# A change to a kernel

A Trainium2 kernel in Tile for eight cores. Each change is traced through the code before it is run; then its result is given, and at the end why.

## The inputs

From the reference program:

~~~python
D_MODEL = 1024
BATCH = 1
SEQ = 2048
DEPTH = 1
CHUNK = 64
QBLK = 128
MIX_WIDTH = D_MODEL
DIFF_QK_DIM = 64
DIFF_V_DIM = 2 * DIFF_QK_DIM
DIFF_HEADS = (MIX_WIDTH // 2) // DIFF_V_DIM
SB_DIM = 64
SB_HEADS = (MIX_WIDTH // 2) // SB_DIM
NUM_BUCKETS = 32
MAX_DISTANCE = 128
D_FF = ((8 * D_MODEL + 3 * 256 - 1) // (3 * 256)) * 256
EPS = 1e-6
DIFF_Q_COLS = DIFF_HEADS * 2 * DIFF_QK_DIM
DIFF_V_COLS = DIFF_HEADS * DIFF_V_DIM
SB_COLS = SB_HEADS * SB_DIM
IN_COLS = 2 * DIFF_Q_COLS + DIFF_V_COLS + 3 * SB_COLS
SPLIT_POINTS = (DIFF_Q_COLS, 2 * DIFF_Q_COLS, 2 * DIFF_Q_COLS + DIFF_V_COLS,
                2 * DIFF_Q_COLS + DIFF_V_COLS + SB_COLS,
                2 * DIFF_Q_COLS + DIFF_V_COLS + 2 * SB_COLS)
kernel_name = "hymba_diffattn_stickbreaking_block"
_drawn_inputs = setup_float32
def setup_float32(seed: int = 0) -> dict:
    key = jax.random.key(0)
    ks = jax.random.split(key, 20)
    f32 = jnp.float32
    def gain(k, shape):
        return 1.0 + 0.05 * jax.random.normal(k, shape, f32)
    return {
        "x": jax.random.normal(ks[0], (BATCH, SEQ, D_MODEL), f32),
        "norm1_w": gain(ks[1], (DEPTH, D_MODEL)),
        "w_in": jax.random.normal(ks[2], (DEPTH, D_MODEL, IN_COLS), f32) * D_MODEL ** -0.5,
        "q_norm_w": gain(ks[3], (DEPTH, DIFF_QK_DIM)),
        "k_norm_w": gain(ks[4], (DEPTH, DIFF_QK_DIM)),
        "lambda_q1": 0.1 * jax.random.normal(ks[5], (DEPTH, DIFF_QK_DIM), f32),
        "lambda_k1": 0.1 * jax.random.normal(ks[6], (DEPTH, DIFF_QK_DIM), f32),
        "lambda_q2": 0.1 * jax.random.normal(ks[7], (DEPTH, DIFF_QK_DIM), f32),
        "lambda_k2": 0.1 * jax.random.normal(ks[8], (DEPTH, DIFF_QK_DIM), f32),
        "diff_out_norm_w": gain(ks[9], (DEPTH, DIFF_V_DIM)),
        "sb_out_norm_w": gain(ks[10], (DEPTH, SB_DIM)),
        "w_out": jax.random.normal(ks[11], (DEPTH, MIX_WIDTH, D_MODEL), f32) * MIX_WIDTH ** -0.5,
        "norm2_w": gain(ks[12], (DEPTH, D_MODEL)),
        "w_gate": jax.random.normal(ks[13], (DEPTH, D_MODEL, D_FF), f32) * D_MODEL ** -0.5,
        "w_up": jax.random.normal(ks[14], (DEPTH, D_MODEL, D_FF), f32) * D_MODEL ** -0.5,
        "w_down": jax.random.normal(ks[15], (DEPTH, D_FF, D_MODEL), f32) * D_FF ** -0.5,
        "rel_bias": 0.5 * jax.random.normal(ks[16], (NUM_BUCKETS, DIFF_HEADS), f32),
    }
def setup_float32(seed=0):
    import zlib
    import numpy as np
    out = dict(_drawn_inputs(seed))
    spreads = {}
    factors = {'lambda_q1': 8.0, 'lambda_k2': 3.289}
    for name, (base, spread) in spreads.items():
        noise = np.random.default_rng([zlib.crc32(name.encode()), seed]).standard_normal(out[name].shape)
        drawn = base * np.exp(spread * noise) if base else spread * noise
        out[name] = __import__('jax').numpy.asarray(drawn.astype(out[name].dtype))
    for name, factor in factors.items():
        out[name] = (out[name] * factor).astype(out[name].dtype)
    return out
def setup_inputs():
    return {k: jnp.asarray(v).astype(jnp.bfloat16) for k, v in setup_float32(0).items()}
~~~

## The kernel

This version passes the check below. Parts that the changes do not touch are left out, as marked.

~~~python
import numpy as np
import concourse.bass as bass
import concourse.tile as tile
from concourse import mybir
from concourse.kernels.custom_comms.mesh import (
    tile_mesh_allgather_device,
    tile_mesh_alltoall_device,
)
AF = mybir.ActivationFunctionType
ALU = mybir.AluOpType
AX = mybir.AxisListType
BF = mybir.dt.bfloat16
F32 = mybir.dt.float32
GROUPS = [list(range(8))]
EPS = 1e-6
NEG = -30000.0
DEBUG = True
def input_shard_spec():
    return {"rel_bias": (None, ("core_a", "core_b"))}
def _bucket(rel):
    nb, max_exact, max_distance = 16, 8, 128
    ret = (rel > 0).astype(np.int64) * nb
    n = np.abs(rel)
    nf = np.maximum(n, 1).astype(np.float32)
    large = max_exact + (
        np.log(nf / np.float32(max_exact))
        / np.float32(np.log(max_distance / max_exact))
        * np.float32(nb - max_exact)
    ).astype(np.int64)
    large = np.minimum(large, nb - 1)
    return ret + np.where(n < max_exact, n, large)
def _constants():
    import ml_dtypes
    bf = ml_dtypes.bfloat16
    ident = np.eye(128, dtype=np.float32)
    rev = ident[:, ::-1]
    p = np.arange(128)
    k = 127 - np.arange(128)
    sbmask = np.where(k[None, :] >= p[:, None], NEG, 0.0)
    cst = np.concatenate([ident, rev, sbmask], axis=1).astype(bf)
    s = np.arange(384)
    onehot = (_bucket(127 - s)[None, :] == np.arange(32)[:, None]).astype(bf)
    comp = np.repeat((np.arange(8) % 2)[:, None], 128, axis=1).astype(np.float32)
    return cst, onehot, comp
class Plan:
    ENGINES = ("PE", "ACT", "DVE", "POOL", "SP", "NONE")
    def __init__(self, slots, t0=0.0):
        self.slots = {k: [t0] * n for k, n in slots.items()}
        self.tasks = []
        self.t0 = t0
        self.holders = {}
    def add(self, eng, cost, fn, deps=(), prio=0.0, acq=(), rel=(), lat=0.0, after=0.0):
        t = {
            "eng": eng, "cost": cost, "fn": fn, "deps": [d for d in deps if d is not None],
            "prio": (prio, len(self.tasks)), "acq": acq, "rel": rel, "lat": lat, "after": after,
            "end": None,
        }
        self.tasks.append(t)
        return t
    def run(self):
        free = {e: self.t0 for e in self.ENGINES}
        pending = list(self.tasks)
        users = {}
        for t in self.tasks:
# ... lines 65 to 68 left out
        while pending:
            best = None
            for e in self.ENGINES:
                cands = []
                for t in pending:
                    if t["eng"] != e or any(d["end"] is None for d in t["deps"]):
                        continue
                    r = max(free[e], t["after"])
                    for d in t["deps"]:
                        same = d["eng"] == e
                        gap = 0.0 if same and e == "PE" else (0.07 if same else 0.2)
                        r = max(r, d["end"] + d["lat"] + gap)
                    ok = True
                    for pool, _ in t["acq"]:
                        if not self.slots[pool]:
                            ok = False
                            break
                        r = max(r, min(self.slots[pool]))
                    if ok:
                        cands.append((r, t))
                if not cands:
                    continue
                te = min(c[0] for c in cands)
                near = [c for c in cands if c[0] <= te + 0.04]
                c = min(near, key=lambda c: c[1]["prio"])
                if best is None or c[0] < best[0]:
                    best = (c[0], c[1], e)
            if best is None:
                for t in pending[:400]:
                    if all(d["end"] is not None for d in t["deps"]):
                        print("STUCK", t["eng"], t["fn"].__qualname__[-60:], t["prio"], t["acq"])
                print("STUCK", self.slots)
            assert best is not None, "no schedulable task"
            start, t, e = best
            for pool, key in t["acq"]:
                s = self.slots[pool]
                s.remove(min(s))
            t["end"] = start + t["cost"]
            if e != "NONE":
                free[e] = t["end"]
            for r in t["rel"]:
                users[r] -= 1
                last[r] = max(last.get(r, 0.0), t["end"])
                if users[r] == 0:
                    self.slots[r[0]].append(last[r] + 0.2)
# ... lines 114 to 118 left out
    def report(self):
        import collections
        nb = int(max(t["end"] for t in self.order) / 10) + 1
        for e in self.ENGINES[:4]:
            h = [0.0] * nb
# ... lines 124 to 128 left out
        for t in self.order:
            n = t["fn"].__qualname__.split("kernel.<locals>.")[-1].split(".")[0] if t["fn"] else "gate"
            a = g.setdefault((n, t["prio"][0]), [1e9, 0])
            a[0] = min(a[0], t["end"] - t["cost"]); a[1] = max(a[1], t["end"])
        for k, v in g.items():
            print("PLAN", k, round(v[0], 1), round(v[1], 1))
def kernel(tc, ins, outs):
# ... lines 136 to 145 left out
    wvec_d = nc.dram_tensor("k_wvec", [1, 384], BF)
    from contextlib import ExitStack
    with ExitStack() as es:
        const = es.enter_context(tc.sbuf_pool(name="const", bufs=1))
        wpool = es.enter_context(tc.sbuf_pool(name="weights", bufs=1))
        pj_cm = tc.sbuf_pool(name="proj", bufs=1, side="right")
        pj = pj_cm.__enter__()
        attn_cm = tc.sbuf_pool(name="attn", bufs=1)
        work_cm = tc.sbuf_pool(name="work", bufs=3)
        small = es.enter_context(tc.sbuf_pool(name="small", bufs=4))
        attn = attn_cm.__enter__()
        work = work_cm.__enter__()
        ps_s = es.enter_context(tc.psum_pool(name="ps_s", bufs=4))
        ps_pd = es.enter_context(tc.psum_pool(name="ps_pd", bufs=1))
        ps_ps = es.enter_context(tc.psum_pool(name="ps_ps", bufs=1))
        ps_d = es.enter_context(tc.psum_pool(name="ps_d", bufs=2))
        xres = [const.tile([128, 1024], BF, name=f"x{h}") for h in range(2)]
        def load_x(h):
            nc.sync.dma_start(
                out=xres[h][:], in_=x[0, bass.ds(pid * 128 + h * 1024, 128), :]
            )
        ET = mybir.EngineType
        ENG = {ET.PE, ET.Activation, ET.DVE, ET.Pool, ET.SP}
# ... lines 169 to 171 left out
        mhalf = const.tile([128, 16], F32, name="mhalf")
        nc.vector.memset(mhalf[:], -0.5)
        warm = const.tile([128, 1], F32, name="warm")
        nc.scalar.activation(warm[:], mhalf[:, 0:1], AF.Tanh)
        cst = const.tile([128, 384], BF, name="cst")
        nc.scalar.dma_start(out=cst[:], in_=cst_d[:, :])
        ident, rev, sbmask = (cst[:, k * 128 : (k + 1) * 128] for k in range(3))
        w1t = pj.tile([128, 8], BF, name="w1t")
        nc.scalar.dma_start(out=w1t[:], in_=ins["norm1_w"][0, :].rearrange("(c p) -> p c", p=128))
        revf = pj.tile([128, 128], F32, name="revf")
        nc.scalar.dma_start(out=revf[:], in_=revf_d[:, :])
        win = pj.tile([128, 8, 448], BF, name="win")
        hd = pid // 2
# ... lines 185 to 192 left out
        ):
            nc.sync.dma_start(
                out=win[:, :, dst : dst + width], in_=wv[:, :, bass.ds(src, width)]
            )
        load_x(1)
        relb = const.tile([32, 1], BF, name="relb")
        nc.sync.dma_start(out=relb[:], in_=ins["rel_bias"][:, :])
        oneh = pj.tile([32, 384], BF, name="oneh")
        nc.sync.dma_start(out=oneh[:], in_=onehot_d[:, :])
        qkw = const.tile([64, 2], BF, name="qkw")
        nc.sync.dma_start(out=qkw[:, 0:1], in_=ins["q_norm_w"][0, :].unsqueeze(1))
        nc.sync.dma_start(out=qkw[:, 1:2], in_=ins["k_norm_w"][0, :].unsqueeze(1))
        lamv = const.tile([128, 4, 64], BF, name="lamv")
        for n, nm in enumerate(("lambda_q1", "lambda_k1", "lambda_q2", "lambda_k2")):
            nc.sync.dma_start(out=lamv[:, n, :], in_=ins[nm][0:1, :].to_broadcast([128, 64]))
        comp = const.tile([128, 1], F32, name="comp")
        nc.sync.dma_start(out=comp[:], in_=comp_d[bass.ds(pid, 1), :].rearrange("o p -> p o"))
        b15 = const.tile([128, 1], BF, name="b15")
        nc.sync.dma_start(out=b15[:], in_=ins["rel_bias"][15:16, :].to_broadcast([128, 1]))
        wsb = const.tile([128, 64], BF, name="wsb")
        nc.sync.dma_start(out=wsb[:], in_=ins["sb_out_norm_w"][0:1, :].to_broadcast([128, 64]))
        wdo = const.tile([128, 128], BF, name="wdo")
        nc.sync.dma_start(out=wdo[:], in_=ins["diff_out_norm_w"][0:1, :].to_broadcast([128, 128]))
        def scale_win(eng, dst, width):
            eng.tensor_tensor(
                out=win[:, :, dst : dst + width], in0=win[:, :, dst : dst + width],
                in1=w1t[:].unsqueeze(2).to_broadcast([128, 8, width]), op=ALU.mult,
            )
        qtd = attn.tile([128, 16, 128], BF, name="qtd")
        qts = attn.tile([128, 16, 128], BF, name="qts")
        ktd = attn.tile([128, 16, 128], BF, name="ktd")
        kt = attn.tile([128, 16, 128], BF, name="kt")
        vt = attn.tile([128, 16, 194], BF, name="vt")
        send = [attn.tile([128, 8, 192], BF, name=f"send{h}") for h in range(2)]
        NF = 3
        fac = [attn.tile([128, 514], F32, name=f"fac{n}") for n in range(NF)]
        nc.vector.memset(qtd[64:128, :, :], 0.0)
        nc.vector.memset(qts[0:64, :, :], 0.0)
        nc.gpsimd.memset(ktd[64:128, :, :], 1.0)
        nc.vector.memset(vt[:, :, 192:193], 1.0)
        for n in range(NF):
            nc.vector.memset(fac[n][:, 0:1], 1.0)
        ones1 = pj.tile([1, 1], F32, name="ones1")
        nc.vector.memset(ones1[:], 1.0)
        pieces = ((0, 0, 4), (0, 4, 8), (1, 0, 8))
        uT = [pj.tile([128, 8, (b - a) * 128], BF, name=f"uT{n}") for n, (h, a, b) in enumerate(pieces)]
        ssall = [pj.tile([1, 8, 128], F32, name=f"ssall{h}") for h in range(2)]
        rcol = const.tile([128, 16], F32, name="rcol")
        ecol = const.tile([128, 16], F32, name="ecol")
        with tc.collective(
            replica_groups=GROUPS, shared_outs=[t[:] for t in uT + ssall], sems=5
        ) as cc:
            def flip(half):
                pt = ps_s.tile([128, 8, 128], BF, name="s")
                for c in range(8):
                    nc.tensor.transpose(
                        pt[:, c, :], xres[half][:, c * 128 : (c + 1) * 128], rev
                    )
                return pt
            def cast(n, mine):
                cc.remote_dma_broadcast_einops(
                    uT[n][:], mine[:].rearrange("p c t -> p (c t)"),
                    remote_sem=cc.sems[n], repeat="R p f -> S p R f",
                )
            def square(half):
                sqj = pj.tile([128, 1024], BF, name="sqj")
                ss = small.tile([128, 1], F32, name="ss1")
                nc.scalar.activation(sqj[:], xres[half][:], AF.Square, accum_out=ss[:])
                return ss
            def row(half, ss):
                prow = ps_d.tile([128, 512], F32, name="pd")
                nc.tensor.matmul(prow[0:1, 0:128], lhsT=ss[:], rhs=revf[:], start=True, stop=True)
                srow = pj.tile([1, 128], F32, name="srow", bufs=2)
                nc.vector.tensor_copy(srow[:], prow[0:1, 0:128])
                cc.remote_dma_broadcast_einops(
                    ssall[half][:], srow[:], remote_sem=cc.sems[3 + half],
                    repeat="R p f -> S p R f",
                )
            mines = [
                pj.tile([128, c1 - c0, 128], BF, name=f"mine{n}")
                for n, (h, c0, c1) in enumerate(pieces)
            ]
            pt = flip(0)
            nc.vector.tensor_copy(mines[0][:], pt[:, 0:4, :])
            nc.scalar.copy(mines[1][:], pt[:, 4:8, :])
            cast(0, mines[0])
            cast(1, mines[1])
            scale_win(nc.vector, 0, 64)
            scale_win(nc.gpsimd, 64, 64)
            scale_win(nc.vector, 128, 64)
            ss = square(0)
            row(0, ss)
            scale_win(nc.gpsimd, 192, 64)
            scale_win(nc.vector, 256, 64)
            scale_win(nc.vector, 320, 128)
            pt = flip(1)
            nc.vector.tensor_copy(mines[2][:, 0:4, :], pt[:, 0:4, :])
            nc.scalar.copy(mines[2][:, 4:8, :], pt[:, 4:8, :])
            cast(2, mines[2])
            ss = square(1)
            row(1, ss)
            for n in range(3):
                cc.wait_inc(cc.sems[n], 16, acquire=[uT[n][:]])
            for half in range(2):
                cc.wait_inc(cc.sems[3 + half], 16, acquire=[ssall[half][:]])
        qkf = const.tile([64, 2], F32, name="qkf")
        wqk = const.tile([64, 1], F32, name="wqk")
        lprod = const.tile([128, 2, 64], F32, name="lprod")
        lsum = const.tile([128, 2], F32, name="lsum")
        lexp = const.tile([128, 2], F32, name="lexp")
        lam1 = const.tile([128, 1], F32, name="lam1")
        coef = const.tile([128, 1], F32, name="coef")
        wdf = const.tile([128, 128], F32, name="wdf")
        wrow = pj.tile([1, 384], BF, name="wrow")
        tb = const.tile([128, 256], BF, name="tb")
        b15f = const.tile([128, 1], F32, name="b15f")
        K = {}
        def k_wqk():
            nc.vector.tensor_copy(qkf[:], qkw[:])
            nc.vector.tensor_scalar(
                out=wqk[:], in0=qkf[:, 0:1], scalar1=qkf[:, 1:2], scalar2=0.125,
                op0=ALU.mult, op1=ALU.mult,
            )
        def k_lam():
            lv = lamv[:].rearrange("p (g t) d -> p g t d", t=2)
            nc.vector.tensor_mul(lprod[:], lv[:, :, 0, :], lv[:, :, 1, :])
            nc.vector.tensor_reduce(out=lsum[:], in_=lprod[:], axis=AX.X, op=ALU.add)
        def k_exp():
            nc.scalar.activation(lexp[:], lsum[:], AF.Exp)
        def k_coef():
            nc.vector.tensor_scalar(
                out=lam1[:], in0=lexp[:, 0:1], scalar1=lexp[:, 1:2], scalar2=1.0 + (0.8 - 0.6),
                op0=ALU.subtract, op1=ALU.add,
            )
            nc.vector.tensor_scalar(
                out=coef[:], in0=lam1[:], scalar1=comp[:], scalar2=-1.0,
                op0=ALU.mult, op1=ALU.mult,
            )
            nc.vector.tensor_scalar(
                out=coef[:], in0=coef[:], scalar1=1.0, scalar2=None, op0=ALU.add
            )
            nc.vector.tensor_scalar(
                out=wdf[:], in0=wdo[:], scalar1=1.0 - (0.8 - 0.6), scalar2=None, op0=ALU.mult
            )
            nc.vector.tensor_copy(b15f[:], b15[:])
        def k_bias():
            K["pw"] = ps_s.tile([128, 512], F32, name="s")
            nc.tensor.matmul(
                K["pw"][0:1, 0:384], lhsT=relb[:], rhs=oneh[:], start=True, stop=True
            )
        def k_row():
            nc.vector.tensor_copy(wrow[:], K["pw"][0:1, 0:384])
        def k_hankel():
            nc.sync.dma_start(out=wvec_d[:, :], in_=wrow[:])
            wap = wvec_d[:, :]
            hank = bass.AP(tensor=wap.tensor, offset=wap.offset, ap=[[1, 128], [1, 256]])
            nc.sync.dma_start(out=tb[:], in_=hank)
        def k_mask():
            nc.vector.memset(tb[0:64, 0:64], NEG)
        RS = {}
        def row_sums(half):
            pc = RS[half] = ps_s.tile([128, 512], F32, name="s")
            for m in range(8):
                nc.tensor.matmul(
                    pc[:, m : m + 1],
                    lhsT=ssall[half][0:1, m, :],
                    rhs=ones1[:], start=True, stop=True,
                )
        def row_ms(half):
            sl = slice(half * 8, half * 8 + 8)
            pc = RS[half]
            ms = RS[half, "m"] = small.tile([128, 8], F32, name="ms_x")
            nc.vector.tensor_scalar(
                out=ms[:], in0=pc[:, 0:8], scalar1=1.0 / 1024, scalar2=EPS,
                op0=ALU.mult, op1=ALU.add,
            )
            nc.vector.tensor_scalar(
                out=ecol[:, sl], in0=ms[:], scalar1=EPS, scalar2=None, op0=ALU.mult
            )
        def row_pow(half):
            sl = slice(half * 8, half * 8 + 8)
            nc.gpsimd.tensor_tensor(
                out=rcol[:, sl], in0=RS[half, "m"][:], in1=mhalf[:, 0:8], op=ALU.pow
            )
        wg = wpool.tile([128, 8, 2816], BF, name="wg")
        wu = wpool.tile([128, 8, 2816], BF, name="wu")
        landed = const.tile([128, 1], BF, name="landed")
        def k_mark():
            K["mark"] = nc.gpsimd.tensor_copy(landed[:], uT[2][:, 7, 1023:1024])
        def k_weights():
            wgv = ins["w_gate"][0].rearrange("(c p) f -> p c f", p=128)
            wuv = ins["w_up"][0].rearrange("(c p) f -> p c f", p=128)
            for q in range(4):
                sl = slice(q * 704, (q + 1) * 704)
                for dst, src in ((wg, wgv), (wu, wuv)):
                    dma = nc.sync.dma_start(out=dst[:, :, sl], in_=src[:, :, sl])
                    tc.add_manual_dep(
                        dma.ins, K["mark"].ins.name,
                        mybir.DependencyInfo(
                            mybir.DependencyClass.Sync, mybir.DependencyReason.DATA
                        ),
                        reason="bulk weights after the gather",
                    )
        head.__exit__(None, None, None)
        pl = Plan(
            {"s": 4, "po": 1, "pv": 1, "pd": 2, "fac": NF, "pb": 3, "a": 3, "at": 3, "e": 3,
             "qkn": 3, "tt": 2, "o": 2, "obd": 2},
            t0=0.0,
        )
        add = pl.add
        def pe(n):
            return n / 1950.0
        def act(n, extra=0.0):
            return n / 1200.0 + 0.06 + extra
        def rms(ss_task, ss, n, width, tag, prio, box, key, eps=EPS):
            def ms():
                t = small.tile([128, width], F32, name="ms_" + tag)
                nc.vector.tensor_scalar(
                    out=t[:], in0=box[ss][:], scalar1=1.0 / n, scalar2=eps,
                    op0=ALU.mult, op1=ALU.add,
                )
                box[key + "m"] = t
            def pw():
                r = small.tile([128, width], F32, name="rs_" + tag)
                nc.gpsimd.tensor_tensor(
                    out=r[:], in0=box[key + "m"][:], in1=mhalf[:, 0:width], op=ALU.pow
                )
                box[key] = r
            a = add("DVE", 0.07, ms, [ss_task], prio)
            return add("POOL", 0.6, pw, [a], prio)
        kready, qready, vready, dready, pj_last = {}, {}, {}, {}, []
        def project(b, prio):
            half, blk = divmod(b, 8)
            if half == 0:
                uv = [uT[c // 4][:, blk, (c % 4) * 128 : (c % 4) * 128 + 128] for c in range(8)]
            else:
                uv = [uT[2][:, blk, c * 128 : c * 128 + 128] for c in range(8)]
            B = {}
            pool, tag = (ps_s, "s") if b in (2, 3) else (ps_d, "pd")
            key = (tag, f"proj{b}")
            def mm(c0):
                def f():
                    if c0 == 0:
                        B["pp"] = pool.tile([128, 512], F32, name=tag)
                    for c in range(c0, c0 + 2):
                        nc.tensor.matmul(
                            B["pp"][:, 0:448], lhsT=uv[c], rhs=win[:, c, :],
                            start=(c == 0), stop=(c == 7),
                        )
                return f
            m = None
            for c0 in (0, 2, 4, 6):
                m = add("PE", pe(896), mm(c0), [m], -2.5 if b < 4 and c0 < 4 else prio,
                        acq=[key] if c0 == 0 else (),
                        after=9.0 if half else (3.0 if c0 > 2 else 0.0))
            def qk():
                return B["pp"][:, 0:256].rearrange("p (g e d) -> p g e d", g=2, e=2)
            def f_sq():
                B["sq"] = small.tile([128, 2, 64], F32, name="sqqk", bufs=2)
                nc.scalar.activation(B["sq"][:], qk()[:, :, 0, :], AF.Square)
            def f_ss():
                B["ss"] = small.tile([128, 2], F32, name="ssqk")
                nc.vector.tensor_reduce(out=B["ss"][:], in_=B["sq"][:], axis=AX.X, op=ALU.add)
            def f_cp():
                B["qkn"] = work.tile([128, 2, 2, 64], BF, name="qkn")
                nc.scalar.activation(
                    B["qkn"][:, :, 1, :], qk()[:, :, 1, :], AF.Copy, scale=rcol[:, b : b + 1]
                )
            def f_v():
                nc.scalar.activation(
                    vt[:, b, 0:192], B["pp"][:, 256:448], AF.Copy, scale=rcol[:, b : b + 1]
                )
            def f_qkn():
                nc.vector.tensor_tensor(
                    out=B["qkn"][:, :, 0, :], in0=qk()[:, :, 0, :],
                    in1=B["r"][:].unsqueeze(2).to_broadcast([128, 2, 64]), op=ALU.mult,
                )
            sq = add("ACT", 0.16, f_sq, [m], prio)
            cp = add("ACT", 0.25, f_cp, [m, rs_task[b // 8]], prio, acq=[("qkn", b)], rel=[key])
            ss = add("DVE", 0.2, f_ss, [sq], prio)
            vready[b] = add("ACT", 0.31, f_v, [m, rs_task[b // 8]], prio, rel=[key])
            r = rms(ss, "ss", 64, 2, "qk", prio, B, "r", ecol[:, b : b + 1])
            qn = add("DVE", 0.2, f_qkn, [r, cp], prio, rel=[key])
            ks = ("s", f"pt{b}")
            def f_t():
                B["pt"] = ps_s.tile([128, 8, 128], BF, name="s")
                nc.tensor.transpose(B["pt"][:, 0, :], B["qkn"][:, 0].rearrange("p e d -> p (e d)"), rev)
                nc.tensor.transpose(B["pt"][:, 1, :], B["qkn"][:, 1].rearrange("p e d -> p (e d)"), ident)
            tr = add("PE", 0.22, f_t, [qn], prio, acq=[ks], rel=[("qkn", b)])
            def f_qd():
                nc.vector.tensor_scalar(
                    out=qtd[0:64, b, :], in0=B["pt"][0:64, 0, :], scalar1=wqk[:], scalar2=None,
                    op0=ALU.mult,
                )
            def f_qs():
                nc.scalar.copy(qts[64:128, b, :], B["pt"][64:128, 0, :])
            def f_k():
                nc.scalar.copy(kt[:, 15 - b, :], B["pt"][:, 1, :])
            def f_kd():
                nc.gpsimd.tensor_copy(ktd[0:64, 15 - b, :], kt[0:64, 15 - b, :])
            qd = add("DVE", 0.19, f_qd, [tr, k1], prio, rel=[ks])
            qs = add("ACT", 0.16, f_qs, [tr], prio, rel=[ks])
            k = add("ACT", 0.16, f_k, [tr], prio, rel=[ks])
            kd = add("POOL", 0.2, f_kd, [k], prio)
            qready[b], kready[b], dready[b] = qs, k, [qd, kd]
            pj_last.append(tr)
        nfac, chain = [0], {}
        sent = {}
        def stick(i, prio):
            half, blk = divmod(i, 8)
            n = i + 1
            B = {}
            prev_scan, prev_key, prev_pv = None, None, None
            for c0 in range(0, n, 4):
                cw = min(4, n - c0)
                prev_scan, prev_key, prev_pv = stick_chunk(
                    i, n, c0, cw, prio, B, prev_scan, prev_key, prev_pv
                )
            def f_sq():
                B["sqo"] = small.tile([128, 64], F32, name="sqo", bufs=2)
                B["sso"] = small.tile([128, 1], F32, name="sso")
                nc.scalar.activation(B["sqo"][:], B["po"][:], AF.Square, accum_out=B["sso"][:])
            def f_cp():
                B["ob"] = small.tile([128, 64], F32, name="ob", bufs=2)
                nc.scalar.copy(B["ob"][:], B["po"][:])
            def f_send():
                nc.vector.scalar_tensor_tensor(
                    out=send[half][:, blk, 128:192], in0=B["ob"][:], scalar=B["r"][:],
                    in1=wsb[:], op0=ALU.mult, op1=ALU.mult,
                )
            sq = add("ACT", 0.2, f_sq, [prev_pv], -3.0, rel=[("po", i)])
            cp = add("ACT", 0.11, f_cp, [prev_pv], -3.0, rel=[("po", i)])
            r = rms(sq, "sso", 64, 1, "so", prio, B, "r")
            sent["s", i] = add("DVE", 0.15, f_send, [r, cp], prio)
        def stick_chunk(i, n, c0, cw, prio, B, prev_scan, prev_key, prev_pv):
            w = cw * 128
            kb = 15 - i + c0
            C = {}
# ... lines 531 to 537 left out
            def f_z():
                z = C["z"] = ps_s.tile([128, 512], F32, name="s")
# ... lines 540 to 554 left out
            def f_th():
                nc.scalar.activation(fb[:, 1 : 1 + w], C["z"][:, 0:w], AF.Tanh, scale=-0.0625)
            def f_f():
                nc.gpsimd.tensor_scalar(
                    out=fb[:, 1 : 1 + w], in0=fb[:, 1 : 1 + w], scalar1=0.5, scalar2=0.5,
                    op0=ALU.mult, op1=ALU.add,
                )
            def f_scan():
                pb = work.tile([128, 514], F32, name="pb")
                init = 1.0 if first else B["pb"][:, 512:513]
                nc.vector.tensor_tensor_scan(
                    out=pb[:, 0 : 1 + w], data0=fb[:, 0 : 1 + w], data1=fb[:, 0 : 1 + w],
                    initial=init, op0=ALU.mult, op1=ALU.bypass,
                )
                B["pb"] = C["pb"] = pb
            def f_sub():
                a = C["a"] = work.tile([128, 512], BF, name="a")
                pb = C["pb"]
                nc.vector.tensor_tensor(
                    out=a[:, 0:w], in0=pb[:, 0:w], in1=pb[:, 1 : 1 + w], op=ALU.subtract
                )
            def f_t():
                pt = C["pt"] = ps_s.tile([128, 8, 128], BF, name="s")
                for t in range(cw):
                    nc.tensor.transpose(pt[:, t, :], C["a"][:, t * 128 : (t + 1) * 128], ident)
            def f_at():
                C["at"] = work.tile([128, 4, 128], BF, name="at")
                nc.scalar.copy(C["at"][:, 0:cw, :], C["pt"][:, 0:cw, :])
            def f_pv():
                if first:
                    B["po"] = ps_ps.tile([128, 64], F32, name="po")
                for t in range(cw):
                    j = i - c0 - t
                    nc.tensor.matmul(
                        B["po"][:], lhsT=C["at"][:, t, :], rhs=vt[:, j, 0:64],
                        start=(first and t == 0), stop=(lastc and t == cw - 1),
                    )
# ... lines 592 to 608 left out
        def diff(i, prio, gate):
            half, blk = divmod(i, 8)
            n = i + 1
            B = {}
            chunks = [[i, i - 1] if i else [i]]
            far = list(range(i - 2, -1, -1))
            chunks += [far[m : m + 4] for m in range(0, len(far), 4)]
            done, pv = 0, None
            for ci, blks in enumerate(chunks):
                pv = diff_chunk(i, n, ci, blks, done, B, prio, pv, gate)
                done += len(blks)
            def f_ob():
                B["ob"] = small.tile([128, 129], F32, name="obd", bufs=2)
                nc.scalar.copy(B["ob"][:], B["pv"][:])
            def f_rl():
                rl = B["rl"] = small.tile([128, 1], F32, name="rl")
                nc.vector.reciprocal(rl[:], B["ob"][:, 128:129])
            def f_send():
                nc.vector.tensor_scalar(
                    out=send[half][:, blk, 0:128], in0=B["ob"][:, 0:128], scalar1=B["rl"][:],
                    scalar2=coef[:], op0=ALU.mult, op1=ALU.mult,
                )
            t = add("ACT", 0.17, f_ob, [pv], -3.0, rel=[("pv", i)], acq=[("obd", i)])
            t = add("DVE", 0.08, f_rl, [t], -3.0)
            sent["d", i] = add("DVE", 0.2, f_send, [t], -3.0, rel=[("obd", i)])
        def diff_chunk(i, n, ci, blks, done, B, prio, prev_pv, gate):
            w = len(blks) * 128
            C = {}
            sk, ek = ("s", f"l{i}_{ci}"), ("e", f"e{i}_{ci}")
            def f_l():
                s = C["s"] = ps_s.tile([128, 512], F32, name="s")
                if ci == 0:
                    nc.tensor.matmul(s[:, 0:w], lhsT=ident, rhs=tb[:, 0:w], start=True, stop=False)
                for t, j in enumerate(blks):
                    nc.tensor.matmul(
                        s[:, t * 128 : (t + 1) * 128], lhsT=ktd[:, 15 - j, :], rhs=qtd[:, i, :],
                        start=(ci > 0), stop=(ci > 0 or t == len(blks) - 1),
                    )
            def f_e():
                e = C["e"] = work.tile([128, 4, 128], BF, name="e")
                ev = e[:].rearrange("p a b -> p (a b)")
                if ci == 0:
                    nc.scalar.activation(ev[:, 0:w], C["s"][:, 0:w], AF.Exp)
                else:
                    nc.scalar.activation(ev[:, 0:w], C["s"][:, 0:w], AF.Exp, bias=b15f[:])
            def f_pv():
                if ci == 0:
                    B["pv"] = ps_pd.tile([128, 129], F32, name="pv")
                for t, j in enumerate(blks):
                    nc.tensor.matmul(
                        B["pv"][:], lhsT=C["e"][:, t, :], rhs=vt[:, j, 64:193],
                        start=(done + t == 0), stop=(done + t == n - 1),
                    )
# ... lines 662 to 670 left out
        L = {}
        h1, hT, u2, htask, hdone = [None] * 2, [None] * 2, [None] * 2, [None] * 2, [[], []]
        def mix(half, prio, arrive):
            B = {}
            def f_yd():
                rv = recv[half]
                yd = B["yd"] = wdp.tile([128, 4, 128], F32, name="yd")
                rr = rv[:, :, 0:128].rearrange("p (h c) d -> p h c d", c=2)
                nc.vector.tensor_add(yd[:], rr[:, :, 0, :], rr[:, :, 1, :])
            def f_sq():
                B["ss"] = small.tile([128, 4], F32, name="yss")
                for h in range(4):
                    sq = small.tile([128, 128], BF, name="ysq", bufs=2)
                    nc.scalar.activation(
                        sq[:], B["yd"][:, h, :], AF.Square, accum_out=B["ss"][:, h : h + 1]
                    )
            def f_msb():
                B["mx"] = wdp.tile([128, 1024], BF, name="mix")
                nc.gpsimd.tensor_copy(
                    B["mx"][:, 512:1024].rearrange("p (r d) -> p r d", r=8),
                    recv[half][:, :, 128:192],
                )
            def f_mh(h):
                def f():
                    nc.vector.scalar_tensor_tensor(
                        out=B["mx"][:, h * 128 : (h + 1) * 128], in0=B["yd"][:, h, :],
                        scalar=B["r"][:, h : h + 1], in1=wdf[:], op0=ALU.mult, op1=ALU.mult,
                    )
                return f
# ... lines 700 to 704 left out
            def f_t(src, key):
                def f():
                    B[key] = ps_d.tile([128, 8, 128], BF, name="pd")
                    for c in range(8):
                        nc.tensor.transpose(
                            B[key][:, c, :], B[src][:, c * 128 : (c + 1) * 128], ident
                        )
                return f
            def f_ev(key, dst, name):
                def f():
                    B[dst] = wdp.tile([128, 8, 128], BF, name=name, bufs=2 if name == "u2" else 1)
                    nc.vector.tensor_copy(B[dst][:], B[key][:])
                return f
# ... lines 718 to 721 left out
            def f_mm(d, c0):
                def f():
                    if c0 == 0:
                        B["pp", d] = ps_d.tile([128, 512], F32, name="pd")
                    for c in range(c0, c0 + 2):
                        nc.tensor.matmul(
                            B["pp", d][:], lhsT=B["mixT"][:, c, :],
                            rhs=L["wo"][:, c, d * 512 : (d + 1) * 512],
                            start=(c == 0), stop=(c == 7),
                        )
                return f
            def f_h(d):
                def f():
                    if d == 0:
                        h1[half] = wdp.tile([128, 1024], F32, name=f"h{half}")
                    nc.vector.tensor_add(
                        h1[half][:, d * 512 : (d + 1) * 512], B["pp", d][:],
                        xres[half][:, d * 512 : (d + 1) * 512],
                    )
                return f
            for d in range(2):
                kd = ("pd", f"wo{half}{d}")
                m = None
                for c0 in (0, 2, 4, 6):
                    m = add("PE", pe(1024), f_mm(d, c0), [ev, m, L["wo_task"]], prio,
                            acq=[kd] if c0 == 0 else ())
                hd_.append(add("DVE", 0.6, f_h(d), [m] + hd_, prio, rel=[kd]))
            def f_sq2():
                B["u"] = wdp.tile([128, 1024], BF, name="mix")
                B["ss2"] = small.tile([128, 1], F32, name="ss1")
                nc.scalar.activation(B["u"][:], h1[half][:], AF.Square, accum_out=B["ss2"][:])
            def f_u():
                nc.vector.scalar_tensor_tensor(
                    out=B["u"][:], in0=h1[half][:], scalar=B["r2"][:], in1=L["w2b"][:],
                    op0=ALU.mult, op1=ALU.mult,
                )
            s2 = add("ACT", 1.03, f_sq2, hd_, prio)
            r2 = rms(s2, "ss2", 1024, 1, "n1", prio, B, "r2")
            uu = add("DVE", 1.2, f_u, [r2], prio)
            k2 = ("pd", f"ut{half}")
            tr2 = add("PE", 0.84, f_t("u", "pt2"), [uu], prio, acq=[k2])
            def f_u2():
                f_ev("pt2", "u2T", "u2")()
                u2[half] = B["u2T"]
                hT[half] = wdp.tile([128, 22, 128], BF, name=f"hT{half}")
            htask[half] = add("DVE", 0.6, f_u2, [tr2], prio, rel=[k2])
        def gateup(half, fg, prio):
            B = {}
            kp = ("pd", f"gu{half}_{fg}")
            def f_mm(q):
                k, t = (0, 0, 2, 2)[q], q % 2
                wt = wg if k == 0 else wu
                def f():
                    if q == 0:
                        B["pp"] = ps_d.tile([128, 4, 128], F32, name="pd")
                    fi = fg * 2 + t
                    for c in range(8):
                        nc.tensor.matmul(
                            B["pp"][:, k + t, :], lhsT=wt[:, c, fi * 128 : (fi + 1) * 128],
                            rhs=u2[half][:, c, :], start=(c == 0), stop=(c == 7),
                        )
                return f
            m = [None]
            for q in range(4):
                m.append(add("PE", pe(1024), f_mm(q), [htask[half], m[-1]], prio,
                             acq=[kp] if q == 0 else ()))
            def f_tt():
                B["tt"] = wdp.tile([128, 2, 128], F32, name="tt", bufs=2)
                nc.scalar.activation(B["tt"][:], B["pp"][:, 0:2, :], AF.Tanh, scale=0.5)
            def f_gg():
                B["gg"] = B["tt"]
                nc.vector.scalar_tensor_tensor(
                    out=B["gg"][:], in0=B["tt"][:], scalar=1.0, in1=B["pp"][:, 0:2, :],
                    op0=ALU.add, op1=ALU.mult,
                )
            def f_h():
                nc.vector.tensor_mul(
                    hT[half][:, fg * 2 : fg * 2 + 2, :], B["gg"][:], B["pp"][:, 2:4, :]
                )
            tt = add("ACT", act(256), f_tt, [m[4]], prio, acq=[("tt", (half, fg))])
            gg = add("DVE", 0.34, f_gg, [tt], prio, )
            hdone[half].append(
                add("DVE", 0.34, f_h, [gg], prio, rel=[("tt", (half, fg)), kp])
            )
        def down(half, d, prio):
            B = {}
            sl = slice(d * 512, (d + 1) * 512)
            ka = ("pd", f"dn{half}_{d}")
            def f_mm(f0):
                def g():
                    if f0 == 0:
                        B["acc"] = ps_d.tile([128, 512], F32, name="pd")
                    for f in (f0, f0 + 1):
                        nc.tensor.matmul(
                            B["acc"][:], lhsT=hT[half][:, f, :], rhs=L["wd"][f // 2][:, f % 2, sl],
                            start=(f == 0), stop=(f == 21),
                        )
                return g
            def f_o():
                o = B["o"] = wdp.tile([128, 512], BF, name="o", bufs=2)
                nc.vector.scalar_tensor_tensor(
                    out=o[:], in0=B["acc"][:], scalar=0.5, in1=h1[half][:, sl],
                    op0=ALU.mult, op1=ALU.add,
                )
            def f_g():
                if "eb" not in L:
                    L["eb"] = wpool.tile([128, 4, 8, 512], BF, name="wg")
                ev = L["eb"][:, half * 2 + d]
                tile_mesh_allgather_device(
                    tc, ev, B["o"][:], "R p f -> S p R f", replica_groups=GROUPS
                )
            def f_s():
                nc.sync.dma_start(
                    out=out[0, half * 1024 : (half + 1) * 1024, sl].rearrange(
                        "(r p) d -> p r d", p=128
                    ),
                    in_=L["eb"][:, half * 2 + d],
                )
            m = None
            for f0 in range(0, 22, 2):
                m = add("PE", pe(1024), f_mm(f0), [m, L["wd_task"]] + hdone[half], prio,
                        acq=[ka] if f0 == 0 else ())
            ok = ("o", (half, d))
            o = add("DVE", 0.62, f_o, [m], prio, acq=[ok], rel=[ka])
            g = add("POOL", 1.0, f_g, [o] + hdone[1], prio, lat=5.0, rel=[ok])
            add("SP", 0.1, f_s, [g], prio)
        k1 = add("DVE", 0.2, k_wqk, (), -2.6, after=2.5)
        k2 = add("DVE", 0.4, k_lam, (), 2.0, after=5.0)
        k3 = add("ACT", 0.1, k_exp, [k2], 2.0)
        k4 = add("DVE", 0.5, k_coef, [k3], 2.0)
        k5 = add("PE", 0.3, k_bias, (), -2.6, acq=[("s", "bias")], after=2.5)
        k6 = add("DVE", 0.47, k_row, [k5], -2.6, rel=[("s", "bias")])
        k7 = add("SP", 3.0, k_hankel, [k6], -2.6, lat=3.0)
        k8 = add("DVE", 0.1, k_mask, [k7], 2.0)
        k9 = add("POOL", 0.1, k_mark, (), -2.6, after=10.0)
        add("SP", 1.0, k_weights, [k9, k7], -2.6)
        rs_task = []
        for h in range(2):
            kr = ("s", f"rs{h}")
            t = add("PE", 0.6, lambda h=h: row_sums(h), (), 4.0 * h - 2.0, acq=[kr], after=2.0 + 6 * h)
            t = add("DVE", 0.2, lambda h=h: row_ms(h), [t], -2.0, rel=[kr])
            rs_task.append(add("POOL", 0.7, lambda h=h: row_pow(h), [t], -2.0))
        for b in range(16):
            project(b, 0.65 * b - 1.5)
        for i in range(16):
            stick(i, float(i))
        gate = add("NONE", 0.0, None, [k8, k4] + [d for b in range(16) for d in dready[b]])
        for i in range(16):
            diff(i, 5.0 + 0.1 * i if i < 8 else 13.0 + 0.3 * (i - 8), gate)
        def f_late():
            pj_cm.__exit__(None, None, None)
            nonlocal wdp
            wdp = es.enter_context(
                tc.sbuf_pool(name="late", bufs=1, side="right", reuse_waits="tile")
            )
            recv.extend(wdp.tile([128, 8, 192], BF, name=f"recv{h}") for h in range(2))
            L["w2b"] = wdp.tile([128, 1024], BF, name="w2b")
            nc.sync.dma_start(
                out=L["w2b"][:], in_=ins["norm2_w"][0:1, :].to_broadcast([128, 1024])
            )
            L["wo"] = wdp.tile([128, 8, 1024], BF, name="wo")
            nc.sync.dma_start(
                out=L["wo"][:], in_=ins["w_out"][0].rearrange("(c p) d -> p c d", p=128)
            )
        wdp, recv = None, []
        L["wo_task"] = add("SP", 0.2, f_late, pj_last, -10.0, lat=10.0)
        def f_a2a(half):
            def f():
                tile_mesh_alltoall_device(tc, recv[half][:], send[half][:], replica_groups=GROUPS)
            return f
        arrive = []
        for half in range(2):
            deps = [sent[k, i] for k in "sd" for i in range(half * 8, half * 8 + 8)]
            arrive.append(
                add("POOL", 1.0, f_a2a(half), deps + [L["wo_task"]], -5.0, lat=4.0)
            )
        def f_fin():
            work_cm.__exit__(None, None, None)
            attn_cm.__exit__(None, None, None)
            fin = es.enter_context(tc.sbuf_pool(name="fin", bufs=1, reuse_waits="tile"))
            L["wd"] = []
            for f in range(11):
                t = fin.tile([128, 2, 1024], BF, name=f"wd{f}")
                nc.sync.dma_start(
                    out=t[:],
                    in_=ins["w_down"][0, f * 256 : (f + 1) * 256, :].rearrange(
# ... lines 908 to 918 left out
        for half in range(2):
            for d in range(2):
                down(half, d, 90.0 + half * 2 + d)
        with tc.manual_schedule(engines=ENG):
            pl.run()
        if DEBUG:
            pl.report()
~~~

## The check

Each version is built for the chip and then run in the instruction-level simulator with its race detector on. The run must end, and the outputs must be finite and agree with the reference within bounds. A version can fail by a data race, a semaphore race, a deadlock, NaN or inf, wrong values, a read of memory that it has not written, or a refusal by the build. The simulator fills memory that was never written with NaN and refuses most reads of bytes that still belong to an earlier tile. Tile gives a tile its slot at its first write; tiles of one tag take their slots in the order in which the code first writes them, while other ready work may be reordered; a deadlock over slots is found when the kernel is built.

## Change 1, to the kernel above

~~~diff
--- before.py
+++ after.py
@@ -14,6 +14,7 @@
 GROUPS = [list(range(8))]
 EPS = 1e-6
 NEG = -30000.0
+LOGIT_SAFE = -1.0
 DEBUG = True
 def input_shard_spec():
     return {"rel_bias": (None, ("core_a", "core_b"))}
@@ -255,9 +256,9 @@
                     remote_sem=cc.sems[n], repeat="R p f -> S p R f",
                 )
             def square(half):
-                sqj = pj.tile([128, 1024], BF, name="sqj")
+                sqj = kt[:, 8 * half : 8 * half + 8, :].rearrange("p a b -> p (a b)")
                 ss = small.tile([128, 1], F32, name="ss1")
-                nc.scalar.activation(sqj[:], xres[half][:], AF.Square, accum_out=ss[:])
+                nc.scalar.activation(sqj, xres[half][:], AF.Square, accum_out=ss[:])
                 return ss
             def row(half, ss):
                 prow = ps_d.tile([128, 512], F32, name="pd")
@@ -349,6 +350,79 @@
             nc.sync.dma_start(out=tb[:], in_=hank)
         def k_mask():
             nc.vector.memset(tb[0:64, 0:64], NEG)
+        bnd = const.tile([1, 4], F32, name="bnd")
+        flag = const.tile([1, 1], mybir.dt.int32, name="flag")
+        def k_bound_t():
+            K["wt"] = ps_s.tile([128, 512], F32, name="s")
+            nc.tensor.matmul(
+                K["wt"][0:1, 0:64], lhsT=wqk[:], rhs=revf[0:64, 64:128], start=True, stop=True
+            )
+        def k_bound():
+            nc.vector.tensor_reduce(
+                out=bnd[:, 0:1], in_=K["wt"][0:1, 0:64], axis=AX.X, op=ALU.max,
+                apply_absolute_value=True,
+            )
+            nc.vector.tensor_reduce(
+                out=bnd[:, 1:2], in_=wrow[:], axis=AX.X, op=ALU.max, apply_absolute_value=True
+            )
+            nc.vector.tensor_scalar(
+                out=bnd[:, 2:3], in0=bnd[:, 0:1], scalar1=65.0, scalar2=bnd[:, 1:2],
+                op0=ALU.mult, op1=ALU.add,
+            )
+            nc.vector.tensor_scalar(
+                out=bnd[:, 3:4], in0=bnd[:, 2:3], scalar1=LOGIT_SAFE, scalar2=None, op0=ALU.is_le
+            )
+            nc.vector.tensor_scalar(
+                out=flag[:], in0=bnd[:, 3:4], scalar1=-1.0, scalar2=1.0, op0=ALU.mult, op1=ALU.add
+            )
+        cands = attn.tile([128, 16, 5], F32, name="cands")
+        top = attn.tile([128, 16], F32, name="top")
+        rest = attn.tile([128, 1], F32, name="rest")
+        wide = attn.tile([128, 128], BF, name="wide")
+        def row_max(s):
+            nc.vector.memset(wide[:], 0.0)
+            for i in range(16):
+                cand = cands[:, i, :]
+                far = list(range(i - 2, -1, -1))
+                chunks = [[i, i - 1] if i else [i]]
+                chunks += [far[m : m + 4] for m in range(0, len(far), 4)]
+                for ci, blks in enumerate(chunks):
+                    w = len(blks) * 128
+                    if ci == 0:
+                        nc.tensor.matmul(
+                            s[:, 0:w], lhsT=ident, rhs=tb[:, 0:w], start=True, stop=False
+                        )
+                    k0 = 15 - blks[0]
+                    nc.tensor.matmul(
+                        s[:, 0:w], lhsT=qtd[:, i, :], rhs=ktd[:, k0 : k0 + len(blks), :],
+                        start=(ci > 0), stop=True,
+                    )
+                    nc.vector.tensor_reduce(
+                        out=cand[:, ci : ci + 1], in_=s[:, 0:w], axis=AX.X, op=ALU.max
+                    )
+                    if ci:
+                        nc.vector.tensor_scalar(
+                            out=cand[:, ci : ci + 1], in0=cand[:, ci : ci + 1], scalar1=b15f[:],
+                            scalar2=None, op0=ALU.add,
+                        )
+                nc.vector.tensor_reduce(
+                    out=top[:, i : i + 1], in_=cand[:, 0 : len(chunks)], axis=AX.X, op=ALU.max
+                )
+                nc.vector.tensor_scalar(
+                    out=wide[:, 64:65], in0=top[:, i : i + 1], scalar1=-1.0, scalar2=None,
+                    op0=ALU.mult,
+                )
+                nc.vector.tensor_add(rest[:], top[:, i : i + 1], wide[:, 64:65])
+                nc.vector.tensor_scalar(
+                    out=wide[:, 65:66], in0=rest[:], scalar1=-1.0, scalar2=None, op0=ALU.mult
+                )
+                nc.tensor.matmul(s[:, 0:128], lhsT=wide[:], rhs=ident, start=True, stop=True)
+                nc.vector.tensor_copy(qtd[64:66, i, :], s[64:66, 0:128])
+        def guard():
+            s = ps_pd.tile([128, 512], F32, name="pv")
+            unsafe = nc.values_load(flag[0:1, 0:1], min_val=0, max_val=1)
+            with tc.If(unsafe > 0, preferred_fallthrough_block=False):
+                row_max(s)
         RS = {}
         def row_sums(half):
             pc = RS[half] = ps_s.tile([128, 512], F32, name="s")
@@ -865,7 +939,9 @@
             project(b, 0.65 * b - 1.5)
         for i in range(16):
             stick(i, float(i))
-        gate = add("NONE", 0.0, None, [k8, k4] + [d for b in range(16) for d in dready[b]])
+        kb = add("PE", 0.1, k_bound_t, [k1], 2.0, acq=[("s", "bound")], after=6.0)
+        kb = add("DVE", 0.9, k_bound, [kb, k6], 2.0, rel=[("s", "bound")])
+        gate = add("NONE", 0.0, guard, [k8, k4, kb] + [d for b in range(16) for d in dready[b]])
         for i in range(16):
             diff(i, 5.0 + 0.1 * i if i < 8 else 13.0 + 0.3 * (i - 8), gate)
         def f_late():
~~~

### Trace

1. The diff, hunk by hunk.
 - `LOGIT_SAFE = -1.0`: a new constant.
 - `square`: the scrap output moves from tile `sqj` in `pj` to `kt[:, 8*half : 8*half+8, :]` in `attn`.
 - `bnd`, `flag`: new `const` tiles of one partition. `k_bound_t` takes a `ps_s` tile of tag `s`; `k_bound` reads it together with `wrow`.
 - `cands`, `top`, `rest`, `wide`: new `attn` tiles. `row_max` uses PE and DVE and writes `qtd[64:66, i, :]`.
 - `guard`: a `ps_pd` tile of tag `pv`, a register load of `flag`, and a `tc.If`.
 - Plan: two tasks `kb`, and `gate` now runs `guard` and also depends on `kb`.

2. Does the scrap in `kt` collide with real keys? `square(0)` writes blocks 0 to 7 and `square(1)` blocks 8 to 15, 1024 bf16 elements each, the same count as `xres[half]`. The two inner dims are contiguous, so the rearrange is valid. The keys come later from `nc.scalar.copy(kt[:, 15 - b, :], ...)`, also on ACT, one block for each b from 0 to 15, so every scrap block is overwritten. The readers `f_kd` and the stick chunks depend on `kready`-type tasks; `kd = add("POOL", 0.2, f_kd, [k], prio)` shows it for the first. Tile tracks the write-after-write on one tile. Nothing reads the scrap.

3. Space. `attn` gains 320 + 64 + 4 + 256 bytes, about 672 padded, and `const` about 64. `pj` loses 2048, so the early peak falls. In the late phase `pj` is gone while `attn` is still open.
 Left side: const about 7968, weights 90112, attn 35648, work 16992 and small about 5600, or 156320.
 Right side before `f_fin`: recv 6144, w2b 2048, wo 16384, yd and mixT 2048 together, mix 2048, two u2 4096, `h0` and `h1` 8192, `hT0` and `hT1` 11264, tt 2048 and o 2048, or 56320. The sum is near 212600 against about 212800. After `f_fin` the new attn bytes are gone. The work pool has lines left out, so the figure is approximate; the growth is 736 bytes.

4. `k_bound_t`: `lhsT=wqk[:]` is [64, 1] fp32, and `rhs=revf[0:64, 64:128]` is fp32 on the same 64 partitions. `revf[p, 127-p]` is 1, so p = 0..63 lands in columns 127..64: a full permutation. The output `K["wt"][0:1, 0:64]` holds every `wqk` value, and `k_bound` reads exactly these 64. `wqk` is written by `k1`, which is a dependency.

5. `revf` and `wrow` live in `pj`, which `f_late` closes. Could either be read after that? `f_late` needs all of `pj_last`, so the transpose of block 15, whose chain has priority 0.65·15 − 1.5 = 8.25. The `kb` tasks have priority 2.0 and are ready from about 6.0. Among ready tasks within 0.04 the lowest priority number goes first, so `kb` precedes projection work of blocks 6 and up on PE (2.4 and more) and on DVE. A full `s` pool only delays it: its slot request has the same earliest time as any rival's. `k_row` (k6) fills all 384 of `wrow` first. The question closes with `c = min(near, key=lambda c: c[1]["prio"])`.

6. `k_bound` values: column 2 is 65·max|wqk| + max|wrow|, not negative. The test `is_le` against −1.0 gives 0, and `flag` = 0·(−1) + 1 = 1. The branch is therefore always taken, and `row_max` must be right. All operands sit on partition 0; scalar pointer `bnd[:, 1:2]` is fp32. `flag` is an exact int32 1, inside 0..1.

7. The `pv` slot. `ps_pd` has one slot; `s` is [128, 512] fp32, 2048 bytes, one bank, and the old [128, 129] tile is padded to a bank as well. PSUM stays 4 + 1 + 1 + 2 = 8 banks. Could a diff tile hold the slot when `guard` asks? Every `diff_chunk` receives `gate`; its task list is left out. The first `f_pv` needs `f_e` of a chunk gated on `gate`, and `guard` is emitted at that task, so `s` is first written and released before `B["pv"]`. The line in `run` that calls `fn` is left out as well; `if t["fn"] else "gate"` in `report` shows that functions may be absent or present.

8. `row_max`, i = 0: `chunks` = [[0]], w = 128, k0 = 15. `ident` times `tb[:, 0:128]` with start, then `qtd[:, 0, :]` against `ktd[:, 15:16, :]` accumulating. The result has queries on partitions, while `f_l` has keys there. Is the bias then transposed wrongly? `hank` steps [1, 128], [1, 256], so `tb[p, f]` = wvec[p + f], symmetric in each 128 block, the second too (128 + p + f). The mask `tb[0:64, 0:64]` is square and symmetric. The bias fits either layout.

9. Middle trip, i = 7: chunks [7, 6], [5, 4, 3, 2], [1, 0]. k0 = 8, 10, 14 and `ktd` holds block j at 15 − j, so slices 8:10, 10:14, 14:16 are the right blocks in order. Last, i = 15: far has 14 blocks, four chunks, five in all, which fills `cands`' width of 5; w is at most 512, one bank. Each far chunk starts with `start=(ci > 0)`, so the written-bits are cleared for the bank; the Trainium skill's PSUM page states that clearing as bank-wide, and only one group is open here. The far constant `b15f` is added as in `f_e`. Only `0 : len(chunks)` of `cand` is reduced, so no unwritten column is read.

10. The shift. `wide[:, 64]` = −top rounded to bf16, `rest` = top plus that, `wide[:, 65]` = −rest. `wide` is zeroed before the loop. The matmul with `ident` gives out[m, n] = wide[n, m], so rows 64 and 65 carry the two parts per query. `s[64:66, 0:128]` goes to `qtd[64:66, i, :]` on the same partitions, starting at 64. `ktd[64:128]` is 1.0, so `f_l` adds −max to every logit of that query. While block i is measured its rows 64:128 are still 0 from the memset. Numerator and the ones column of `vt` scale alike, so the ratio holds; exponentials come out near 1 at most, and the largest keeps the sum away from 0.

11. Ordering inside the block. PE writes `s`, DVE reduces it, PE writes it again, with one bank throughout. The skill's PSUM page warns that PE and DVE on one bank and quadrant collide. Tile serialises two engines on a bank of one tensor, and the accesses are on tile `s`. DVE chains such as `wide[:, 64:65]` into `rest` are tracked by Tile too, as are `qtd` writes before `f_l`.

12. Legality: DVE inputs have at most one PSUM operand, and the two-input `tensor_add` starts both at partition 0. The matmul's moving operand is [128, n, 128] against an output [128, n·128]; the element counts agree, and `kb = 15 - i + c0` with `f_z` left out does not settle the form. The reduce is a max into fp32. The register load of `flag` comes after `k_bound` through `kb` in the gate's deps.

13. Forecast: no fault follows from the printed lines. The riskiest new access is the taken branch with its write of `qtd[64:66, i, :]`; the arithmetic closes with `nc.gpsimd.memset(ktd[64:128, :, :], 1.0)` and the order with the `gate` dependency. What remains open is the register load and `tc.If` under a manual schedule. A pass is expected.

Verdict before the run: it passes the check (chance of passing: 73 in 100).

### Result

The version passed the check.

## Why change 1 passed

A near version deadlocked:

~~~text
concourse.bass_interp.DeadlockException: Deadlock detected!
Tile s_1260 (needed by I-1257, BassTileConditionalBlock from kernel.py::428) is waiting for a slot of tag 's' (without tag= or offset=, a tile's tag is its name) of pool 'ps_s' (bufs=4); only 1 of that tag's slots is held (by s_1236), but this control-flow block can't start until as many are free as its body uses.
If the tiles on a line above must be live at the same time, raise bufs= for their tag or give some of them another tag.
Core 0, ins I-1495, InstTensorCopy from kernel.py::595 deadlocked waiting for instruction I-1257, BassTileConditionalBlock from kernel.py::428 to start in instruction I-1495
[cut]
~~~

From that version to this one:

~~~diff
--- before.py
+++ after.py
@@ -376,8 +376,12 @@
                 out=flag[:], in0=bnd[:, 3:4], scalar1=-1.0, scalar2=1.0, op0=ALU.mult, op1=ALU.add
             )
-        def row_max():
-            top = work.tile([128, 16], F32, name="top", bufs=1)
+        cands = attn.tile([128, 16, 5], F32, name="cands")
+        top = attn.tile([128, 16], F32, name="top")
+        rest = attn.tile([128, 1], F32, name="rest")
+        wide = attn.tile([128, 128], BF, name="wide")
+        def row_max(s):
+            nc.vector.memset(wide[:], 0.0)
             for i in range(16):
-                cand = small.tile([128, 5], F32, name="cand")
+                cand = cands[:, i, :]
                 far = list(range(i - 2, -1, -1))
                 chunks = [[i, i - 1] if i else [i]]
@@ -385,5 +389,4 @@
                 for ci, blks in enumerate(chunks):
                     w = len(blks) * 128
-                    s = ps_s.tile([128, 512], F32, name="s")
                     if ci == 0:
                         nc.tensor.matmul(
@@ -406,26 +409,19 @@
                     out=top[:, i : i + 1], in_=cand[:, 0 : len(chunks)], axis=AX.X, op=ALU.max
                 )
-            neg = work.tile([128, 2, 16], BF, name="neg", bufs=1)
-            nc.vector.tensor_scalar(
-                out=neg[:, 0, :], in0=top[:], scalar1=-1.0, scalar2=None, op0=ALU.mult
-            )
-            rest = work.tile([128, 16], F32, name="rest", bufs=1)
-            nc.vector.tensor_add(rest[:], top[:], neg[:, 0, :])
-            nc.vector.tensor_scalar(
-                out=neg[:, 1, :], in0=rest[:], scalar1=-1.0, scalar2=None, op0=ALU.mult
-            )
-            pt = ps_s.tile([128, 8, 128], BF, name="s")
-            nc.tensor.transpose(pt[0:32, 0, :], neg[:].rearrange("p g i -> p (g i)"), ident)
-            rows = work.tile([32, 128], BF, name="rows", bufs=1)
-            nc.vector.tensor_copy(rows[:], pt[0:32, 0, :])
-            for g in range(2):
-                nc.sync.dma_start(
-                    out=qtd[64 + g : 65 + g, :, :],
-                    in_=rows[g * 16 : g * 16 + 16, :].unsqueeze(0),
-                )
+                nc.vector.tensor_scalar(
+                    out=wide[:, 64:65], in0=top[:, i : i + 1], scalar1=-1.0, scalar2=None,
+                    op0=ALU.mult,
+                )
+                nc.vector.tensor_add(rest[:], top[:, i : i + 1], wide[:, 64:65])
+                nc.vector.tensor_scalar(
+                    out=wide[:, 65:66], in0=rest[:], scalar1=-1.0, scalar2=None, op0=ALU.mult
+                )
+                nc.tensor.matmul(s[:, 0:128], lhsT=wide[:], rhs=ident, start=True, stop=True)
+                nc.vector.tensor_copy(qtd[64:66, i, :], s[64:66, 0:128])
         def guard():
+            s = ps_pd.tile([128, 512], F32, name="pv")
             unsafe = nc.values_load(flag[0:1, 0:1], min_val=0, max_val=1)
             with tc.If(unsafe > 0, preferred_fallthrough_block=False):
-                row_max()
+                row_max(s)
         RS = {}
         def row_sums(half):
~~~

The easiest place to break was the slots that the `tc.If` body needs. Tile treats the conditional as one unit, and by the message it "can't start until as many are free as its body uses". That rule comes from the message.

In the near version `row_max` called `ps_s.tile([128, 512], F32, name="s")` inside the chunk loop and later took `pt` from the same tag. The body therefore wanted slots of `s`, the tag that the projections, stick chunks and diff chunks share under a hand-made order. The run shows `s_1260`, needed by the conditional block, waiting while `s_1236` held one slot, and a later `InstTensorCopy` waiting for the block to start. With `bufs=4` and one slot held, the three free slots were too few for the body; the message does not name what frees `s_1236`.

In this version the body makes no `tile()` call and needs no slot of `s`. `s = ps_pd.tile([128, 512], F32, name="pv")` stands in `guard` before the `If`; its first write, in `row_max(s)`, takes the one slot of `pv`, and every block reuses that bank. `cands`, `top`, `rest` and `wide` are `attn` tiles made outside. The `pv` tag is otherwise used by `f_pv` of the diff chunks, which receive `gate`, so no earlier diff tile should hold its single slot; the lines in `diff_chunk` that apply the gate are left out.

On a chip. No chip run of this version is shown, and a pass in the simulator leaves that open.

The trace in hindsight. The forecast was right, and step 7 came nearest to the deciding point: it asked whether the `pv` slot is free at `guard`. It did not ask what a conditional body's own allocations demand, which is the rule behind the near version's deadlock; it looked at the outside tile only.

Step 5's count stands, 0.65·5 − 1.5 = 1.75 and 0.65·6 − 1.5 = 2.4, but the order that it draws on PE does not follow. The first `kb` needs a slot of `s`, while the projection of block 6 takes its `pp` from `ps_d`, so that projection can be planned first while `s` is full.

Steps 3, 7 and 12 leaned on left-out lines. The pass settles step 13's doubt about the register load and `tc.If`, and step 12's operand form.

To carry over. When a change adds a `tc.If` to a hand-scheduled Tile kernel, list by tag the tiles that its body is the first to write: the block starts only when enough slots of each such tag are free together, so a tag shared with the surrounding work can deadlock.
